# Hybrid transformer layer over streamed weights with split float32r matmuls

A Trainium2 kernel in Tile, and a series of changes to it. Each change is traced through the code, then its result is given.

`Stream` loads weight chunks over the sync queue into `wraw` tiles and splits each piece into a high and a low float32r part, the high on ScalarE and the low on VectorE. `ws.take()` hands the pieces to `linear` strictly in the order of the list `chunks`, and TensorE multiplies them into PSUM groups (`Group`, `Wide`, `Tok`) built from eight `ps` banks. Evacuation, norms, residual updates and activations are mostly tasks of `Sched`, which are emitted between matmul pieces by `S.pump`, or earlier by `S.need` when a consumer requires them. The counters in `S.left` keep the number of live `T4`, `T2`, `T1` and `ps` tiles within their slots, and Tile derives the semaphores from the order in which the instructions are written. The last part runs the `up` and `down` projections in four quarters and sums `down` into the `dacc` tiles before the final norm.

## The inputs

The reference program's inputs, by name, type and shape:

~~~text
x: float32 [1, 256, 2048]
p: float32 [1, 1, 256, 256]
rel_bias: float32 [32, 16]
norm_pre: float32 [1, 2048]
norm_post: float32 [1, 2048]
ple_w_proj: float32 [1, 256, 2048]
ple_w_gate: float32 [1, 2048, 2048]
a_w_in: float32 [1, 2048, 4096]
a_conv_w: float32 [1, 4, 2048]
a_conv_b: float32 [1, 2048]
a_w_r: float32 [1, 8, 256, 256]
a_b_r: float32 [1, 8, 256]
a_w_i: float32 [1, 8, 256, 256]
a_b_i: float32 [1, 8, 256]
a_lam: float32 [1, 2048]
a_w_out: float32 [1, 2048, 2048]
b_w_in: float32 [0, 2048, 10240]
b_w_out: float32 [0, 1024, 2048]
c_w_in: float32 [0, 2048, 7216]
c_cmp_pos_k: float32 [0, 32, 128]
c_cmp_w1_k: float32 [0, 4096, 512]
c_cmp_w2_k: float32 [0, 512, 128]
c_cmp_pos_v: float32 [0, 32, 128]
c_cmp_w1_v: float32 [0, 4096, 512]
c_cmp_w2_v: float32 [0, 512, 128]
c_w_out: float32 [0, 2048, 2048]
norm_gains_2: float32 [1, 4, 2048]
w_in_2: float32 [1, 2048, 6736]
pool_w_2: float32 [1, 4, 256, 256]
pool_scale_2: float32 [1, 1024]
conv_w_2: float32 [1, 3, 1024]
rel_bias_2: float32 [32, 8]
w_branch_2: float32 [1, 3, 1024, 2048]
w_gate_2: float32 [1, 2048, 6144]
b_gate_2: float32 [1, 3, 2048]
w_out_2: float32 [1, 2048, 2048]
w_up_2: float32 [1, 2048, 8192]
w_down_2: float32 [1, 8192, 2048]
~~~

## The kernel

This version passes the check below. Parts that the changes do not touch are left out, as marked.

~~~python
import math
from contextlib import ExitStack
import numpy as np
import concourse.bass as bass
import concourse.tile as tile
from concourse import mybir
from concourse._compat import with_exitstack
F32 = mybir.dt.float32
F32R = mybir.dt.float32r
AF = mybir.ActivationFunctionType
ALU = mybir.AluOpType
AX = mybir.AxisListType
P = 128
T = 256
D = 2048
KT = D // P
EPS = 1e-6
NHEAD = 8
TOPK = 64
FLT_MASKED = -3.0e38
FLT_TAKEN = -3.4e38
NEG = -1.0e30
_VEC = {}
_NV = 0
for _n, _w in (("g_pre", 16), ("g_post", 16), ("cw", 64), ("cb", 16), ("br", 16), ("bi", 16),
               ("lam", 16), ("g0", 16), ("g1", 16), ("g2", 16), ("g3", 16), ("ps", 8),
               ("cw2", 24)):
    _VEC[_n] = _NV
    _NV += _w
_POOL_FIX = 16
_ATT_GROUPS = 5
class Stream:
    def __init__(self, nc, pool, chunks, raw_bufs, hl_bufs):
        self.nc, self.pool = nc, pool
        self.chunks = chunks
        self.raw_bufs, self.hl_bufs = raw_bufs, hl_bufs
        self.pieces = [(c, p) for c, (_, n) in enumerate(chunks) for p in range(n)]
        self.raw, self.hl = {}, {}
        self.loaded = self.hi_done = self.lo_done = self.used = 0
    def load(self, parts=1, after_first=None):
        if self.loaded >= len(self.chunks):
            return
        ap, _ = self.chunks[self.loaded]
        t = self.pool.tile([P, 2048], F32, tag="wraw", bufs=self.raw_bufs, name=f"wraw{self.loaded}")
        w = ap.shape[1] // parts
        for i in range(parts):
            self.nc.sync.dma_start(t[:, i * w:(i + 1) * w], ap[:, i * w:(i + 1) * w])
            if after_first and i == 0:
                after_first()
        self.raw[self.loaded] = t
        self.loaded += 1
    def piece(self, i):
        c, p = self.pieces[i]
        ap, n = self.chunks[c]
        w = ap.shape[1] // n
        return c, p == n - 1, w, self.raw[c][:, p * w:(p + 1) * w]
    def split_hi(self):
        i = self.hi_done
        if i >= len(self.pieces):
            return 0.0
        _, _, w, src = self.piece(i)
        hi = self.pool.tile([P, 1024], F32R, tag="whi", bufs=self.hl_bufs, name=f"whi{i}")
        lo = self.pool.tile([P, 1024], F32R, tag="wlo", bufs=self.hl_bufs, name=f"wlo{i}")
        self.hl[i] = (hi[:, :w], lo[:, :w])
        self.nc.scalar.activation(hi[:, :w], src, AF.Copy)
        self.hi_done += 1
        return w / 1024
    def split_lo(self):
        i = self.lo_done
        if i >= self.hi_done:
            return 0.0
        c, last, w, src = self.piece(i)
        hi, lo = self.hl[i]
        self.nc.vector.tensor_tensor(lo, src, hi.bitcast(F32), op=ALU.subtract)
        self.lo_done += 1
        if last:
            del self.raw[c]
            self.load()
        return w / 1024
    def split(self):
        self.split_hi()
        self.split_lo()
    def split_first(self, parts):
        _, _, w, src = self.piece(0)
        hi = self.pool.tile([P, 1024], F32R, tag="whi", bufs=self.hl_bufs, name="whi0")
        lo = self.pool.tile([P, 1024], F32R, tag="wlo", bufs=self.hl_bufs, name="wlo0")
# ... lines 87 to 92 left out
    def take(self):
        while self.lo_done <= self.used:
            self.split_lo()
        hl = self.hl.pop(self.used)
        self.used += 1
        return hl
class Task:
    __slots__ = ("eng", "cost", "fn", "deps", "done", "take", "free")
    def __init__(self, eng, cost, fn, deps, take, free):
        self.eng, self.cost, self.fn, self.done = eng, cost, fn, None
        self.deps = [x for x in deps if x is not None]
        self.take, self.free = take or {}, free or {}
class Sched:
    LAG = {"PE": 3}
    def __init__(self, bufs):
        self.q, self.now = [], 0
        self.room = {"ACT": 0.0, "DVE": 0.0, "POOL": 0.0, "PE": 0.0}
        self.left = dict(bufs)
    def add(self, eng, cost, fn, *deps, take=None, free=None):
        t = Task(eng, cost, fn, deps, take, free)
        self.q.append(t)
        return t
    def take(self, tag):
        self.left[tag] -= 1
        assert self.left[tag] >= 0, tag
    def free(self, **tags):
        for tag, n in tags.items():
            self.left[tag] += n
    def make_room(self, **tags):
        for tag, n in tags.items():
            while self.left[tag] < n:
                self.need(next(t for t in self.q if tag in t.free))
# ... lines 125 to 132 left out
    def need(self, *ts):
        for t in ts:
            if t is not None and t.done is None:
                self.need(*t.deps)
                self.emit(t)
    def ready(self, t):
        for x in t.deps:
            if x.done is None:
# ... lines 141 to 144 left out
        return all(self.left[tag] >= n for tag, n in t.take.items())
    def pump(self, us, **used):
        self.now += 1
        for e in self.room:
            self.room[e] = min(self.room[e] + us - used.get(e, 0.0), us)
        for t in list(self.q):
            if t.done is None and self.room[t.eng] > 0 and self.ready(t):
                self.emit(t)
    def flush(self):
        while self.q:
            self.need(self.q[0])
@with_exitstack
def tile_kernel(ctx: ExitStack, tc: tile.TileContext, d):
    nc = tc.nc
    ctx.enter_context(tc.manual_schedule())
    sb = ctx.enter_context(tc.tile_pool(name="sb", bufs=1))
    pp = ctx.enter_context(tc.tile_pool(name="pp", bufs=8, space=bass.MemoryType.PSUM))
# ... lines 162 to 164 left out
    def nm(s):
        uid[0] += 1
        return f"{s}_{uid[0]}"
    S = Sched({"T4": T4_BUFS, "T2": T2_BUFS, "T1": T1_BUFS, "ps": 8})
    def t4(dt=F32, n="t4"):
        S.take("T4")
        return sb.tile([P, 4, T], dt, tag="T4", bufs=T4_BUFS, name=nm(n))
    def t2(dt=F32, n="t2"):
        S.take("T2")
        return sb.tile([P, 2, T], dt, tag="T2", bufs=T2_BUFS, name=nm(n))
    def t1(n="t1"):
        S.take("T1")
        return sb.tile([P, T], F32, tag="T1", bufs=T1_BUFS, name=nm(n))
    def small(w, n):
        return sb.tile([P, w], F32, tag=f"small{w}", bufs=6, name=nm(n))
    def bank():
        S.take("ps")
        return pp.tile([P, 2, T], F32, tag="ps", bufs=8, name=nm("ps"))
    def A(cost, fn, *deps, **bufs):
        return S.add("ACT", cost, fn, *deps, **bufs)
    def Dv(cost, fn, *deps, **bufs):
        return S.add("DVE", cost, fn, *deps, **bufs)
    def Pe(cost, fn, *deps, **bufs):
        return S.add("PE", cost, fn, *deps, **bufs)
    T4 = {i: dict(T4=i) for i in range(5)}
    PS = {i: dict(ps=i) for i in range(5)}
    chunks = []
    def add(name, lo=0, hi=None, pieces=2):
        for i in range(lo, d[name].shape[0] if hi is None else hi):
            chunks.append((d[name][i], pieces))
    for i in range(4):
        add("a_in", i, i + 1)
# ... lines 197 to 216 left out
    add("pool_w")
    add("conv_in", 8)
    for n in range(3):
        for g in range(4):
            add("gate", (n * 4 + g) * 4, (n * 4 + g) * 4 + 4)
            add("branch", (n * 4 + g) * 2, (n * 4 + g) * 2 + 2)
    add("w_out")
    for q in range(4):
        add("up", 16 * q, 16 * q + 16)
        add("down", 16 * q, 16 * q + 16)
    RAW_BUFS, HL_BUFS = 3, 5
    ws = Stream(nc, sb, chunks, RAW_BUFS, HL_BUFS)
    vec = sb.tile([P, _NV], F32, name="vec")
    cst = sb.tile([P, 4 * _POOL_FIX + 2 * P], F32, name="cst")
    X = sb.tile([P, KT, T], F32, name="X")
    nc.sync.dma_start(vec, d["vec"])
    nc.sync.dma_start(X[:, 0:2, :], d["xT"][:, 0:2, :])
    ws.load(4, lambda: nc.sync.dma_start(X[:, 2:4, :], d["xT"][:, 2:4, :]))
    ws.load(2)
    nc.sync.dma_start(X[:, 4:8, :], d["xT"][:, 4:8, :])
    ws.load(2)
    nc.sync.dma_start(X[:, 8:12, :], d["xT"][:, 8:12, :])
    nc.sync.dma_start(X[:, 12:16, :], d["xT"][:, 12:16, :])
    nc.sync.dma_start(cst, d["cst"])
    pool_fix = cst[:, 0:4 * _POOL_FIX]
    ident = cst[:, 4 * _POOL_FIX:4 * _POOL_FIX + P]
    tri = cst[:, 4 * _POOL_FIX + P:4 * _POOL_FIX + 2 * P]
    def V(name, j, n=1):
        c = _VEC[name] + j
        return vec[:, c:c + n]
    one = sb.tile([P, 1], F32, name="one")
    pool.memset(one, 1.0)
    eps = sb.tile([P, 1], F32, name="eps")
    pool.memset(eps, EPS)
    def table(fn):
        act.activation(small(1, "tbl"), one, fn)
    table(AF.Sqrt)
    zero = sb.tile([P, 2 * T], mybir.dt.bfloat16, name="zero")
    dve.memset(zero, 0.0)
    def warm(n):
        b = bank()
        for _ in range(n):
            pe.matmul(b, zero[:, :P], zero, start=True, stop=True)
        S.free(ps=1)
    warm(9)
    class Group:
        def __init__(self, n):
            self.n = n
            S.make_room(ps=(n + 1) // 2)
            self.banks = [bank() for _ in range((n + 1) // 2)]
            self.begun = set()
        def ps(self, m):
            return self.banks[m // 2][:, m % 2, :]
        def mm(self, m, lhsT, rhs, stop):
            b = m // 2
            pe.matmul(self.ps(m), lhsT, rhs, start=b not in self.begun, stop=stop,
                      skip_group_check=True)
            self.begun.add(b)
        def mac(self, m, wh, wl, xh, xl, stop=False):
            self.mm(m, wh, xh, False)
            self.mm(m, wh, xl, False)
            self.mm(m, wl, xh, stop)
    class Wide:
        def __init__(self, n):
            self.n = n
            S.make_room(ps=n)
            self.banks = [bank() for _ in range(n)]
            self.begun = set()
        def mac(self, m, wh, wl, xhl, stop=False):
            pe.matmul(self.banks[m], wh, xhl, start=m not in self.begun, stop=False, skip_group_check=True)
            pe.matmul(self.banks[m][:, 0, :], wl, xhl[:, 0, :], start=False, stop=stop, skip_group_check=True)
            self.begun.add(m)
        def merged(self, box, name, *deps):
            def right():
                box[name] = t4(n=f"m{name}")
                for m in range(self.n):
                    act.activation(box[name][:, m, :], self.banks[m][:, 1, :], AF.Copy)
            def left():
                for m in range(self.n):
                    dve.tensor_tensor(box[name][:, m, :], box[name][:, m, :], self.banks[m][:, 0, :], op=ALU.add)
            return Dv(1.4, left, A(1.5, right, *deps, take=T4[1]), free=PS[self.n])
    class Tok:
        def __init__(self):
            S.make_room(ps=2)
            self.n = 4
            self.banks = [bank() for _ in range(2)]
            self.begun = set()
        def ps(self, t):
            return self.banks[t].rearrange("p a b -> p (a b)")
        def mac(self, t, wh, wl, xh, xl, stop=False):
            ts = slice(t * P, (t + 1) * P)
            o = self.ps(t)
            pe.matmul(o, xh[:, ts], wh, start=t not in self.begun, stop=False)
            pe.matmul(o, xh[:, ts], wl, start=False, stop=False)
            pe.matmul(o, xl[:, ts], wh, start=False, stop=stop)
            self.begun.add(t)
    def half(ap, t):
        return ap.rearrange("p a b -> p (a b)")[:, t * 512:(t + 1) * 512]
    def spread_row(row, lo, w):
        return bass.AP(tensor=row.tensor, offset=row.offset + lo, ap=[[0, P], [1, w]])
    def pumped(tiles):
        l = ws.split_lo()
        h = ws.split_hi()
        us = tiles * 0.3275
        S.pump(us, ACT=0.95 * h, DVE=1.13 * l, PE=us - 0.7)
    def linear(grp, kts, rhs, pieces, last_kt, before=None):
        kts = list(kts)
        per = len(kts) // pieces
        for p in range(pieces):
            hi, lo = ws.take()
            for a in range(per):
                kt = kts[p * per + a]
                x = rhs(kt)
                if isinstance(grp, Tok):
                    c = slice(a * 512, (a + 1) * 512)
                    for t in range(2):
                        grp.mac(t, hi[:, c], lo[:, c], *x[:2], kt == last_kt)
                    continue
                if isinstance(grp, Wide):
                    x = (x[2],)
                else:
                    x = x[:2]
                for m in range(grp.n):
                    c = (a * grp.n + m) * P
                    grp.mac(m, hi[:, c:c + P], lo[:, c:c + P], *x, kt == last_kt)
            if before is not None:
                before(kts[p * per])
            pumped(per * grp.n)
    def full(grp, rhs, n=KT):
        for c in range(n // 4):
            linear(grp, range(4 * c, 4 * c + 4), rhs, 2, n - 1)
    def full_by_bank(grp, rhs, evac, n=KT):
        for c in range(n // 4 - 1):
            linear(grp, range(4 * c, 4 * c + 4), rhs, 2, n - 1)
        S.flush()
        hl = [ws.take(), ws.take()]
        for b in range(2):
            for a in range(4):
                hi, lo = hl[a // 2]
                xh, xl = rhs(n - 4 + a)[:2]
                for m in (2 * b, 2 * b + 1):
                    c = (a % 2 * grp.n + m) * P
                    grp.mac(m, hi[:, c:c + P], lo[:, c:c + P], xh, xl, a == 3)
            evac(b)
    def rhs_of(h, ready=None):
        def get(k):
            if ready is not None:
                S.need(ready[k // 4])
            return h[:, 0, k, :], h[:, 1, k, :], h[:, :, k, :]
        return get
    def hl16(n):
        return sb.tile([P, 2, KT, T], F32R, tag="B32", bufs=2, name=n)
    def bc(ap, n):
        return ap[:, None, :].to_broadcast([P, n, T])
    def q4(h, n):
        return h[:, 0, 4 * n:4 * n + 4, :], h[:, 1, 4 * n:4 * n + 4, :]
    def hi_of(h, x):
        act.activation(h, x, AF.Copy)
    def lo_of(l, x, h):
        dve.tensor_tensor(l, x, h.bitcast(F32), op=ALU.subtract)
    def split_tasks(get, *deps, free=None):
        a = A(0.95, lambda: hi_of(get()[0], get()[2]), *deps)
        return Dv(1.13, lambda: lo_of(get()[1], get()[2], get()[0]), a, free=free)
    def hi_scaled(h, k, src, gname):
        act.activation(h[:, 0, k, :], src, AF.Copy, scale=V(gname, k))
    def lo_scaled(h, k, src, gname):
        dve.scalar_tensor_tensor(h[:, 1, k, :], src, V(gname, k), h[:, 0, k, :].bitcast(F32),
                                 op0=ALU.mult, op1=ALU.subtract)
    def scaled_tasks(h, k0, src, gname, *deps):
        def hi():
            for i in range(4):
                hi_scaled(h, k0 + i, src[:, i, :], gname)
        def lo():
            for i in range(4):
                lo_scaled(h, k0 + i, src[:, i, :], gname)
        return Dv(1.6, lo, A(1.6, hi, *deps))
    def scale_banks(dst, grp, r):
        for b in range(2):
            dve.tensor_tensor(dst[:, 2 * b:2 * b + 2, :], grp.banks[b], bc(r, 2), op=ALU.mult)
    class Norm:
        def __init__(self):
            self.acc = sb.tile([P, T], F32, tag="nacc", bufs=1, name=nm("nacc"))
            self.last = None
            self.n = 0
        def fold(self, sq):
            dve.tensor_tensor(sq[:, 0:2, :], sq[:, 0:2, :], sq[:, 2:4, :], op=ALU.add)
            if self.n == 0:
                dve.tensor_tensor(self.acc, sq[:, 0, :], sq[:, 1, :], op=ALU.add)
            else:
                dve.tensor_tensor(sq[:, 0, :], sq[:, 0, :], sq[:, 1, :], op=ALU.add)
                dve.tensor_tensor(self.acc, self.acc, sq[:, 0, :], op=ALU.add)
            self.n += 1
        def fold2(self, sq):
            dve.tensor_tensor(sq[:, 0, :], sq[:, 0, :], sq[:, 1, :], op=ALU.add)
            dve.tensor_tensor(self.acc, self.acc, sq[:, 0, :], op=ALU.add)
        def tasks(self, srcs, *deps):
            box = []
            def sq():
                box.append(t4(n="sq"))
                w = 4 // len(srcs)
                for i, s in enumerate(srcs):
                    act.activation(box[0][:, w * i:w * i + w, :], s, AF.Square)
            a = A(1.0, sq, *deps, take=T4[1])
            self.last = Dv(1.3, lambda: self.fold(box[0]), a, self.last, free=T4[1])
            return a
        def rstd(self, extra=(), wait=True, fill=(), idle=(0, 0)):
            box = {}
            def sums(ts, first, last):
                for i, s in enumerate(ts):
                    for b in range(2):
                        pe.matmul(box["bk"][:, 0, b:b + 1], s[:, b * P:(b + 1) * P], one,
                                  start=first and i == 0 and b == 0, stop=last and i == len(ts) - 1,
                                  skip_group_check=True)
            def total():
                if "bk" not in box:
                    box["bk"] = bank()
                    sums([self.acc], True, not extra)
                sums(extra, False, True)
                box["ps"] = box["bk"][:, 0, :2]
            def root():
                box["w"] = small(2, "w")
                act.activation(box["w"], box["ps"], AF.Sqrt, scale=1.0 / D, bias=eps)
            def newton():
                v, w = small(2, "v"), box["w"]
                self.c = small(2, "c")
                dve.tensor_scalar(v, box["ps"], 1.0 / D, EPS, op0=ALU.mult, op1=ALU.add)
                dve.reciprocal(w, w)
                dve.scalar_tensor_tensor(v, v, -0.5, w, op0=ALU.mult, op1=ALU.mult)
                dve.tensor_tensor(v, v, w, op=ALU.mult)
                dve.scalar_tensor_tensor(self.c, v, 1.5, w, op0=ALU.add, op1=ALU.mult)
            def spread():
                box["pr"] = box["bk"][:, 1, :]
                for b in range(2):
                    pe.transpose(box["pr"][:, b * P:(b + 1) * P],
                                 self.c[:, b:b + 1].to_broadcast([P, P]), ident)
            def copy():
                self.r = sb.tile([P, T], F32, tag="R", bufs=2, name=nm("R"))
                dve.tensor_copy(self.r, box["pr"])
            t = A(0.3, root, Pe(0.3, total, self.last, take=PS[1]))
            n = Dv(1.0, newton, t)
            sp = Pe(0.5, spread, n)
            t = Dv(0.3, copy, sp, free=PS[1])
            if wait:
                S.need(n)
                for f in fill:
                    f()
                if idle[0]:
                    warm(idle[0])
                S.need(sp)
                if idle[1]:
                    warm(idle[1])
                self.pr = box["pr"]
            return t
    U = hl16("U")
    Y = hl16("Y")
    norm = Norm()
    def u_split(i):
        hi_scaled(U, i, X[:, i, :], "g_pre")
        lo_scaled(U, i, X[:, i, :], "g_pre")
# ... lines 476 to 490 left out
    sp4 = sb.tile([P, 16], F32, name="sp4")
    sp8 = sb.tile([P, 16], F32, name="sp8")
# ... lines 493 to 495 left out
        def s1():
            act.activation(e, lam, AF.Abs)
            act.activation(e, e, AF.Exp, scale=-1.0)
# ... lines 499 to 504 left out
        def s3():
            for c in (13, 11, 9, 7, 5, 3):
                dve.tensor_tensor(h, h, z2, op=ALU.mult)
                dve.tensor_scalar(h, h, 1.0 / c, None, op0=ALU.add)
# ... lines 509 to 522 left out
    def xb_done(m, grp):
        box = {}
        def scale():
            box["xb"], box["xc"] = t4(n="xb"), t4(n="xc")
            scale_banks(box["xb"], grp, n0.r)
        def tap3(i):
            f = 4 * m + i
            act.activation(box["xc"][:, i, :], box["xb"][:, i, :], AF.Identity,
                           scale=V("cw", 48 + f), bias=V("cb", f))
        def taps(i):
            f = 4 * m + i
            xc, xb = box["xc"], box["xb"]
            for j in (2, 1, 0):
                s = 3 - j
                dve.scalar_tensor_tensor(xc[:, i, s:], xb[:, i, :T - s], V("cw", 16 * j + f),
                                         xc[:, i, s:], op0=ALU.mult, op1=ALU.add)
        def hl():
            box["h"], box["l"] = t4(F32R, "xch"), t4(F32R, "xcl")
            hi_of(box["h"], box["xc"])
# ... lines 542 to 548 left out
        def scale():
            box["g"] = t4(n="g")
            scale_banks(box["g"], grp, n0.r)
        def sig():
            box["s"] = t4(n="gs")
            act.activation(box["s"], box["g"], AF.Sigmoid)
        def silu():
            dve.tensor_tensor(box["g"], box["g"], box["s"], op=ALU.mult)
# ... lines 557 to 559 left out
    def ri(m):
# ... lines 561 to 583 left out
        def root():
            box["s"] = t4(n="s")
            act.activation(box["s"], box["r"], AF.Sqrt)
        def tt(o, x, y):
            dve.tensor_tensor(box[o], box[x], box[y], op=ALU.mult)
        def scan():
            for f in range(4):
                dve.tensor_tensor_scan(box["s"][:, f, :], box["a"][:, f, :], box["i"][:, f, :], 0.0,
                                       op0=ALU.mult, op1=ALU.add)
        def one_a(o):
            dve.scalar_tensor_tensor(box[o], box["a"], 1.0, box[o], op0=ALU.add, op1=ALU.mult)
        def decay():
            dve.tensor_scalar(box["a"], box["r"], -1.0, 1.0, op0=ALU.mult, op1=ALU.add)
# ... lines 597 to 607 left out
        y_ready[m] = split_tasks(lambda: (*q4(Y, m), box["s"]), d7, free=T4[1])
    def ahead(k):
        u_split(k + 4)
        u_split(k + 5)
    for m in range(4):
        grp = Group(4)
        if m == 0:
            grp_g = Group(4)
            for c in range(4):
                linear(grp, range(4 * c, 4 * c + 4), rhsU, 2, KT - 1, ahead if c in (1, 2) else None)
                linear(grp_g, range(4 * c, 4 * c + 4), rhsU, 2, KT - 1)
            r_done[0] = norm.rstd(wait=False)
            sp_done[0] = softplus()
            xb_done(0, grp)
# ... lines 622 to 636 left out
    def scaled_copy(n, grp, gname):
        yg[n] = t4(n="yg")
        for i in range(4):
            act.activation(yg[n][:, i, :], grp.ps(i), AF.Copy, scale=V(gname, 4 * n + i))
    def out_done(n, grp, gname):
        a = norm.tasks(grp.banks)
        A(1.6, lambda: scaled_copy(n, grp, gname), a, take=T4[1], free=PS[2])
    def out_last(rhs, fill=(None, None), idle=(0, 0)):
# ... lines 645 to 659 left out
        return grp, t
    def res_mul(n, r):
        dve.tensor_tensor(yg[n], yg[n], bc(r, 4), op=ALU.mult)
    def res_add(n):
        xs = X[:, 4 * n:4 * n + 4, :]
        dve.tensor_tensor(xs, xs, yg[n], op=ALU.add)
        S.free(T4=1)
# ... lines 667 to 679 left out
    H = hl16("H")
# ... lines 681 to 694 left out
    def h_hi(n):
        hi_of(q4(H, n)[0], X[:, 4 * n:4 * n + 4, :])
    def h_lo(n):
        lo_of(q4(H, n)[1], X[:, 4 * n:4 * n + 4, :], q4(H, n)[0])
# ... lines 699 to 731 left out
    G = hl16("G")
# ... lines 733 to 737 left out
        def sig():
            act.activation(box["s"], box["s"], AF.Sigmoid)
        def upd():
            dve.tensor_tensor(box["s"], box["s"], pls[n], op=ALU.mult)
            dve.tensor_tensor(xs, xs, box["s"], op=ALU.add)
# ... lines 743 to 753 left out
    kiT = sb.tile([P, T], F32, name="kiT")
    kv = [None]
    wi = sb.tile([P, 2, 16], F32, name="wi")
# ... lines 757 to 773 left out
    def att_group(i0, n):
        g = Group(n)
        full(g, rhsG)
        if r2_done[0] is None:
            A(1.28, lambda: table(AF.Sqrt))
            r2_done[0] = n2.rstd(wait=False)
        def evac(m):
            dve.tensor_tensor(att_dst(i0 + m), g.ps(m), n2.r, op=ALU.mult)
# ... lines 782 to 806 left out
    def wi_done():
        for b in range(2):
            dve.tensor_scalar(wi[:, b, :], vb[b][:, T:272], n2.c[:, b:b + 1], 0.25,
                              op0=ALU.mult, op1=ALU.mult)
    v_ready = A(0.9, v_done, att_ready[9], take=T4[1])
    wi_ready = Dv(0.3, wi_done, v_ready, free=PS[2])
    sc = [sb.tile([P, P], F32, name="sc0"), sb.tile([P, T], F32, name="sc1")]
    msk = sc
    NK = (P, T)
# ... lines 816 to 825 left out
        def relu():
            box["rl"] = t2(n="rl").rearrange("p a b -> p (a b)")
            act.activation(box["rl"][:, :T + P], box["ps"][:, :T + P], AF.Relu)
# ... lines 829 to 838 left out
    def causal():
        dve.tensor_tensor(sc[0], sc[0], tri, op=ALU.add)
        dve.tensor_tensor(sc[1][:, P:], sc[1][:, P:], tri, op=ALU.add)
    def topk_round(b):
        m8 = small(8, "m8")
        dve.max(m8, sc[b])
        dve.match_replace(sc[b], m8, sc[b], FLT_TAKEN)
    def masks():
        for b in range(2):
            dve.tensor_scalar(sc[b], sc[b], -3.2e38, NEG, op0=ALU.is_gt, op1=ALU.mult)
        causal()
# ... lines 850 to 858 left out
    def band(g):
        bias[g] = t4(n="bias")
        nc.scalar.dma_start(bias[g], d["rel"][g])
    AH, AL = [None, None], [None, None]
    def attention(g, after):
# ... lines 864 to 877 left out
        def logits(b, hp):
            nk = NK[b]
            o = st[b][:, 2 * hp:2 * hp + 2, :nk]
            dve.scalar_tensor_tensor(o, st["ps", b, hp][:, :, :nk], P ** -0.5, o, op0=ALU.mult, op1=ALU.add)
        def maxes(b):
            mx = st["mx", b] = small(4, "mx")
            dve.reduce_max(mx, st[b][:, :, :NK[b]], axis=AX.X)
            dve.tensor_scalar(mx, mx, -1.0, None, op0=ALU.mult)
        def exps(b):
            for h in range(4):
                o = st[b][:, h, :NK[b]]
                act.activation(o, o, AF.Exp, bias=st["mx", b][:, h:h + 1])
        def sums(b):
            sm = st["sm", b] = small(4, "sm")
            dve.reduce_sum(sm, st[b][:, :, :NK[b]], axis=AX.X)
            dve.reciprocal(sm, sm)
        def norms(b):
            for h in range(4):
                o = st[b][:, h, :NK[b]]
                dve.tensor_scalar(o, o, st["sm", b][:, h:h + 1], None, op0=ALU.mult)
# ... lines 898 to 906 left out
        def p0(hp):
            if hp == 0:
                st["p0"] = t4(n="p0")
            act.activation(st["p0"][:, 2 * hp:2 * hp + 2, :], st["t", hp][0], AF.Copy)
        def p1(hp):
            if hp == 0:
                S.take("T2")
                st["p1"] = sb.tile([P, 4, P], F32, tag="T2", bufs=T2_BUFS, name=nm("p1"))
# ... lines 915 to 928 left out
        def out_l(hp):
            hs = slice(2 * hp, 2 * hp + 2)
            lo_of(AL[g][:, hs, :], st["o", hp], AH[g][:, hs, :])
# ... lines 932 to 958 left out
    YS = hl16("YS")
# ... lines 960 to 962 left out
        def scale():
            box["u"], box["s"], box["q"] = t4(n="pu"), t4(n="pws"), t4(n="pq")
            scale_banks(box["u"], grp, n2.r)
# ... lines 966 to 983 left out
        def hi():
            dhl[n] = (t4(F32R, "dh"), t4(F32R, "dl"))
            hi_of(dhl[n][0], box["u"])
# ... lines 987 to 1009 left out
                def y_hi(g=g, grp=grp):
                    for m in range(2):
                        act.activation(YS[:, 0, 2 * g + m, :], grp.ps(m), AF.Copy, scale=V("ps", 2 * g + m))
# ... lines 1013 to 1028 left out
        def tap2():
            box["y"] = t1("yc")
            act.activation(box["y"], box["z"], AF.Copy, scale=V("cw2", 16 + m))
# ... lines 1032 to 1037 left out
        def gate():
            dve.tensor_tensor(box["z"], grp.ps(2), n2.r, op=ALU.mult)
            dve.tensor_tensor(box["y"], box["y"], box["z"], op=ALU.mult)
        def hi():
            hi_of(YS[:, 0, 8 + m, :], box["y"])
        def lo():
            lo_of(YS[:, 1, 8 + m, :], box["y"], YS[:, 0, 8 + m, :])
# ... lines 1045 to 1069 left out
        def load():
            box["b"] = t2(n="bg").rearrange("p a b -> p (a b)")
            nc.scalar.dma_start(box["b"], spread_row(d["bg"], n * D + g * 512, 512))
# ... lines 1073 to 1077 left out
        def sig():
            act.activation(box["s"], box["s"], AF.Sigmoid)
# ... lines 1080 to 1088 left out
        def plus():
            dve.tensor_tensor(acc[g], acc[g], box["s"], op=ALU.add)
# ... lines 1091 to 1104 left out
        def dst(i, b):
            return q4(M[0], g)[i][:, 2 * b:2 * b + 2, :]
        def hi():
            for b in range(2):
                hi_of(dst(0, b), box[b])
        def lo():
            for b in range(2):
                lo_of(dst(1, b), box[b], dst(0, b))
# ... lines 1113 to 1124 left out
    S.free(T4=4)
    norm = Norm()
    def out_wide(n, grp, gname):
        def scale():
            for i in range(4):
                act.activation(yg[n][:, i, :], yg[n][:, i, :], AF.Copy, scale=V(gname, 4 * n + i))
        v = grp.merged(yg, n)
        def sq():
            sqs.append(t4(n="sq"))
            act.activation(sqs[-1], yg[n], AF.Square)
        sqs = []
        a = A(1.0, sq, v, take=T4[1])
        norm.last = Dv(1.3, lambda: norm.fold(sqs[0]), a, norm.last, free=T4[1])
        A(1.6, scale, a)
    rhsM = rhs_of(M[0], m_ready)
    for n in range(4):
        if n == 3:
            A(1.28, lambda: table(AF.Sqrt))
            g, r_copy = out_last(rhsM, idle=(3, 7))
            break
        g = Wide(4)
        full(g, rhsM)
        out_wide(n, g, "g1")
    N = hl16("N")
    n3, norm = norm, Norm()
    def up(n, what):
        for i in range(4):
            (hi_scaled if what == "hi" else lo_scaled)(N, 4 * n + i, X[:, 4 * n + i, :], "g2")
    for b in range(2):
        hs, xs = slice(2 * b, 2 * b + 2), X[:, 2 * b:2 * b + 2, :]
        dve.tensor_tensor(yg[0][:, hs, :], yg[0][:, hs, :], bc(n3.pr, 2), op=ALU.mult)
        dve.tensor_tensor(xs, xs, yg[0][:, hs, :], op=ALU.add)
        for i in range(2 * b, 2 * b + 2):
            hi_scaled(N, i, X[:, i, :], "g2")
        if b == 0:
            S.need(r_copy)
        for i in range(2 * b, 2 * b + 2):
            lo_scaled(N, i, X[:, i, :], "g2")
    S.free(T4=1)
    pumped(8)
    res_mul(1, n3.r)
    res_add(1)
    up(1, "hi")
    scaled_copy(3, g, "g1")
    S.free(ps=2)
    res_mul(2, n3.r)
    up(1, "lo")
    res_add(2)
    def late(n, *deps):
        return Dv(1.6, lambda: up(n, "lo"), A(1.6, lambda: up(n, "hi"), *deps))
    n_ready = {0: None, 1: None, 2: late(2)}
    n_ready[3] = late(3, Dv(2.3, lambda: (res_mul(3, n3.r), res_add(3))))
    for n in range(4):
        norm.tasks([X[:, 4 * n:4 * n + 4, :]], n_ready[3])
    rhsN = rhs_of(N, n_ready)
    r4_done, n4 = [None], norm
    dacc, dacc_t = {}, {}
    ssq = [sb.tile([P, 4], F32, name=f"ssq{t}") for t in range(2)]
    gains, gains_ready = [], []
    def up_done(n, g, HD, ready):
        box = {}
        def rel():
            dve.scalar_tensor_tensor(box["t"], box["t"], 0.0, bc(n4.r, 4), op0=ALU.max, op1=ALU.mult)
        def sqr():
            act.activation(box["t"], box["t"], AF.Square)
        ready[n] = split_tasks(lambda: (*q4(HD, n), box["t"]), A(0.95, sqr, Dv(1.2, rel, r4_done[0], g.merged(box, "t"))),
                               free=T4[1])
    def x_half(n, t):
        return half(X[:, 4 * n:4 * n + 4, :], t)
    def turn(n):
        box = []
        def tr():
            for t in range(2):
                box.append(bank())
                o = box[t].rearrange("p a b -> p (a b)")
                for k in range(4):
                    pe.transpose(o[:, k * P:(k + 1) * P], X[:, 4 * n + k, t * P:(t + 1) * P], ident)
        def back():
            for t in range(2):
                act.activation(x_half(n, t), box[t].rearrange("p a b -> p (a b)"), AF.Copy)
        return A(1.2, back, Pe(1.0, tr, r4_done[0], n_ready[3], take=PS[2]), free=PS[2])
    def load_gains():
        for i in range(2):
            gains.append(sb.tile([P, 4, T], F32, tag="T4", bufs=T4_BUFS, name=f"g3_{i}"))
            nc.sync.dma_start(gains[i].rearrange("p a b -> p (a b)"), spread_row(d["g3"], i * 1024, 1024))
    def square(n, t):
        act.activation(sqd, half(dacc[n], t), AF.Square, accum_out=ssq[t][:, n:n + 1])
    def gain(n, t):
        dve.tensor_tensor(half(dacc[n], t), half(dacc[n], t), half(gains[n // 2], n % 2), op=ALU.mult)
    def down_done(q, n, g):
        def first():
            dacc[n] = t4(n="dacc")
            for t in range(2):
                act.activation(half(dacc[n], t), g.ps(t), AF.Copy)
        def more():
            for t in range(2):
                dve.tensor_tensor(half(dacc[n], t), half(dacc[n], t), g.ps(t), op=ALU.add)
        if q == 0:
            dacc_t[n] = A(1.2, first, take=T4[1], free=PS[2])
            return
        dacc_t[n] = Dv(1.3, more, dacc_t[n], free=PS[2])
        if q == 3:
            t = A(1.4, lambda: [square(n, t) for t in range(2)], dacc_t[n])
            Dv(1.3, lambda: [gain(n, t) for t in range(2)], t, gains_ready[0])
    sqd = sb.tile([P, 512], F32, tag="nacc", bufs=1, name="sqd")
    for q in range(4):
        HD = hl16(f"HD{q}")
        ready = {}
        for n in range(4):
            g = Wide(4)
            full(g, rhsN)
            if r4_done[0] is None:
                A(1.28, lambda: table(AF.Sqrt))
                r4_done[0] = norm.rstd(wait=False)
            up_done(n, g, HD, ready)
        if q == 0:
            for n in range(4):
                turn(n)
        if q == 2:
            gains_ready.append(A(0.1, load_gains, take=T4[2]))
        rh = rhs_of(HD, ready)
        for n in range(4):
            if q == 3 and n == 3:
                break
            g = Tok()
            full(g, rh)
            down_done(q, n, g)
    A(1.28, lambda: table(AF.Sqrt))
    g = Tok()
    for c in range(3):
        linear(g, range(4 * c, 4 * c + 4), rh, 2, KT - 1)
    S.flush()
    hl = [ws.take(), ws.take()]
    def finish(t):
        o = half(dacc[3], t)
# ... lines 1260 to 1263 left out
        dve.reduce_sum(s, ssq[t], axis=AX.X)
        act.activation(w, s, AF.Sqrt, scale=1.0 / D, bias=eps)
        dve.tensor_scalar(v, s, 1.0 / D, EPS, op0=ALU.mult, op1=ALU.add)
        dve.reciprocal(w, w)
# ... lines 1268 to 1270 left out
        for n in range(4):
            xs = x_half(n, t)
            dve.scalar_tensor_tensor(xs, half(dacc[n], t), r, xs, op0=ALU.mult, op1=ALU.add)
            eng = nc.sync if n % 2 else nc.scalar
            eng.dma_start(d["out"][t * P:(t + 1) * P, n * 512:(n + 1) * 512], xs)
    for t in range(2):
        for a in range(4):
            hi, lo = hl[a // 2]
            c = slice(a % 2 * 512, (a % 2 + 1) * 512)
            g.mac(t, hi[:, c], lo[:, c], *rh(KT - 4 + a)[:2], a == 3)
        finish(t)
def _kchunks(w, groups, kper=4):
    k = w.shape[0] // P
    out = []
    for cols in groups:
        a = np.concatenate([w[:, c:c + P] for c in cols], axis=1)
        a = a.reshape(k // kper, kper, P, len(cols) * P).transpose(0, 2, 1, 3)
        out.append(a.reshape(k // kper, P, kper * len(cols) * P))
    return np.ascontiguousarray(np.concatenate(out, axis=0))
def _fours(m, base=0):
    return [[base + (4 * g + i) * P for i in range(4)] for g in range(m // (4 * P))]
def _featT(a):
    t, f = a.shape
    return np.ascontiguousarray(a.T.reshape(f // P, P, t).transpose(1, 0, 2))
def _cols(v):
    return v.reshape(-1, P).T
def _bucket(dist):
    n = np.maximum(dist, 0)
    nf = np.maximum(n, 1).astype(np.float32)
    large = 16 + (np.log(nf / 16) / math.log(8) * 16).astype(np.int32)
    return np.where(n < 16, n, np.minimum(large, 31))
def _pack(i):
# ... lines 1303 to 1306 left out
    g = i["norm_gains_2"][0]
    vecs = [i["norm_pre"][0], i["norm_post"][0], i["a_conv_w"][0].reshape(-1), i["a_conv_b"][0],
            i["a_b_r"][0].reshape(-1), i["a_b_i"][0].reshape(-1), i["a_lam"][0], g[0], g[1], g[2], g[3],
            i["pool_scale_2"][0], i["conv_w_2"][0].reshape(-1)]
    a["vec"] = np.ascontiguousarray(np.concatenate([_cols(v) for v in vecs], axis=1))
    w = i["a_w_in"][0]
    order = []
    for m in range(4):
        order += [[(4 * m + t) * P for t in range(4)], [D + (4 * m + t) * P for t in range(4)]]
    a["a_in"] = _kchunks(w, order)
    ri = np.concatenate([i["a_w_r"][0], i["a_w_i"][0]], axis=2)
    ri = ri.reshape(4, 2, 2, P, 512).transpose(0, 3, 1, 2, 4)
    a["a_ri"] = np.ascontiguousarray(ri.reshape(4, P, 2048))
    a["a_out"] = _kchunks(i["a_w_out"][0], _fours(D))
    w = i["ple_w_proj"][0].reshape(2, P, 2, 2, 512).transpose(2, 1, 3, 0, 4)
    a["ple_proj"] = np.ascontiguousarray(w.reshape(2, P, 2048))
    a["ple_gate"] = _kchunks(i["ple_w_gate"][0], _fours(D))
    w = i["w_in_2"][0]
    o_pool, o_u, o_c, o_b, o_q, o_k, o_v, o_qi, o_ki, o_wi = np.cumsum(
        [0, 1024, 1024, 1024, 1024, 1024, 256, 256, 1024, 64]).tolist()
    ki2 = np.concatenate([w[:, o_ki:o_ki + 64]] * 2, axis=1)
    att = np.concatenate([ki2, w[:, o_qi:o_qi + 1024], w[:, o_k:o_k + 256], w[:, o_q:o_q + 1024]], axis=1)
    a["att"] = _kchunks(att, _fours(2048))
    a["att3"] = _kchunks(att, [[16 * P, 17 * P, 18 * P]])
    vw = np.concatenate([w[:, o_v:o_v + 256], w[:, o_wi:o_wi + 16]], axis=1)
    vw = vw.reshape(4, 4, P, 272).transpose(0, 2, 1, 3)
    a["vwi"] = np.ascontiguousarray(vw.reshape(4, P, 4 * 272))
    a["pool_in"] = _kchunks(w, _fours(1024, o_pool))
    pw = i["pool_w_2"][0].reshape(4, 2, P, 256).transpose(2, 0, 1, 3)
    a["pool_w"] = np.ascontiguousarray(pw.reshape(1, P, 2048))
    a["conv_in"] = _kchunks(w, [[o_u + m * P, o_c + m * P, o_b + m * P] for m in range(8)])
    a["gate"] = _kchunks(i["w_gate_2"][0], _fours(3 * D))
    a["branch"] = np.concatenate([_kchunks(i["w_branch_2"][0, n], _fours(D)) for n in range(3)])
    a["w_out"] = _kchunks(i["w_out_2"][0], _fours(D))
    a["up"] = _kchunks(i["w_up_2"][0], _fours(4 * D))
    w = i["w_down_2"][0]
    a["down"] = np.concatenate([_kchunks(w[q * D:(q + 1) * D], _fours(D)) for q in range(4)])
    t = np.arange(_POOL_FIX)
    fix = np.concatenate([w_ / np.minimum(t + 1, w_) for w_ in (2, 4, 8, 16)])
    tri = np.where(np.arange(P)[None, :] <= np.arange(P)[:, None], 0.0, FLT_MASKED)
    a["cst"] = np.concatenate([np.broadcast_to(fix, (P, 4 * _POOL_FIX)), np.eye(P), tri],
                              axis=1).astype(np.float32)
    rel = i["rel_bias_2"][_bucket(P + np.arange(P)[:, None] - np.arange(T)[None, :])]
    a["rel"] = np.ascontiguousarray(rel.reshape(P, T, 2, 4).transpose(2, 0, 3, 1))
    a["bg"] = np.ascontiguousarray(i["b_gate_2"][0].reshape(1, 3 * D))
    a["g3"] = np.ascontiguousarray(g[3].reshape(1, D))
    return a
def kernel(**inputs):
    import concourse.bacc as bacc
    from concourse.bass_utils import run_bass_kernel_spmd as run
    arrays = _pack({k: np.asarray(v) for k, v in inputs.items()})
    nc = bacc.Bacc("TRN2", target_bir_lowering=False, num_devices=1)
    d, feed = {}, {}
    for name, v in arrays.items():
        feed[f"in_{name}"] = v
        d[name] = nc.dram_tensor(f"in_{name}", v.shape, F32, kind="ExternalInput").ap()
    d["out"] = nc.dram_tensor("outT", (T, D), F32, kind="ExternalOutput").ap()
    with tile.TileContext(nc) as tc:
        tile_kernel(tc, d)
    r = run(nc, [feed], core_ids=[0])
    o = r.results[0]["outT"]
    return np.ascontiguousarray(o.reshape(1, T, D))
~~~

## The check

Each version is built for the chip and then run in the instruction-level simulator with its race detector on. The run must end, and the outputs must be finite and agree with the reference within bounds. A version can fail by a data race (a PSUM bank conflict among them), a semaphore race, a deadlock, NaN or inf, wrong values, a read of memory that it has not written, or a refusal by the build. The simulator fills memory that was never written with NaN and refuses most reads of bytes that still belong to an earlier tile. Tile gives a tile its slot at its first write; tiles of one tag take their slots in the order in which the code first writes them, while other ready work may be reordered; a deadlock over slots is found when the kernel is built.

## Change 1, to the kernel above

~~~diff
--- before.py
+++ after.py
@@ -28,7 +28,7 @@
     _VEC[_n] = _NV
     _NV += _w
 _POOL_FIX = 16
-_ATT_GROUPS = 5
+_UP_ORDER = (1, 2, 4, 8)
 class Stream:
     def __init__(self, nc, pool, chunks, raw_bufs, hl_bufs):
         self.nc, self.pool = nc, pool
@@ -319,7 +319,9 @@
         h = ws.split_hi()
         us = tiles * 0.3275
         S.pump(us, ACT=0.95 * h, DVE=1.13 * l, PE=us - 0.7)
-    def linear(grp, kts, rhs, pieces, last_kt, before=None):
+    def tile_of(w, i, r):
+        return w[:, i // r * r * P + i % r:(i // r + 1) * r * P:r]
+    def linear(grp, kts, rhs, pieces, last_kt, before=None, order=1):
         kts = list(kts)
         per = len(kts) // pieces
         for p in range(pieces):
@@ -337,14 +339,13 @@
                 else:
                     x = x[:2]
                 for m in range(grp.n):
-                    c = (a * grp.n + m) * P
-                    grp.mac(m, hi[:, c:c + P], lo[:, c:c + P], *x, kt == last_kt)
+                    grp.mac(m, tile_of(hi, a * grp.n + m, order), tile_of(lo, a * grp.n + m, order), *x, kt == last_kt)
             if before is not None:
                 before(kts[p * per])
             pumped(per * grp.n)
-    def full(grp, rhs, n=KT):
+    def full(grp, rhs, n=KT, order=1):
         for c in range(n // 4):
-            linear(grp, range(4 * c, 4 * c + 4), rhs, 2, n - 1)
+            linear(grp, range(4 * c, 4 * c + 4), rhs, 2, n - 1, order=order)
     def full_by_bank(grp, rhs, evac, n=KT):
         for c in range(n // 4 - 1):
             linear(grp, range(4 * c, 4 * c + 4), rhs, 2, n - 1)
@@ -1232,7 +1233,7 @@
         ready = {}
         for n in range(4):
             g = Wide(4)
-            full(g, rhsN)
+            full(g, rhsN, order=_UP_ORDER[q])
             if r4_done[0] is None:
                 A(1.28, lambda: table(AF.Sqrt))
                 r4_done[0] = norm.rstd(wait=False)
@@ -1287,6 +1288,9 @@
         a = a.reshape(k // kper, kper, P, len(cols) * P).transpose(0, 2, 1, 3)
         out.append(a.reshape(k // kper, P, kper * len(cols) * P))
     return np.ascontiguousarray(np.concatenate(out, axis=0))
+def _interleave(w, r):
+    n, p, c = w.shape
+    return np.ascontiguousarray(w.reshape(n, p, c // (r * P), r, P).transpose(0, 1, 2, 4, 3).reshape(n, p, c))
 def _fours(m, base=0):
     return [[base + (4 * g + i) * P for i in range(4)] for g in range(m // (4 * P))]
 def _featT(a):
~~~

The change makes `linear` slice its stationary tiles through `tile_of`, passes `_UP_ORDER[q]` as the stride for the `up` groups, and defines `_interleave`. Two things are to be checked: whether `tile_of` yields 128 columns inside one piece of `hi` and `lo` for every order, and whether the columns it picks are those that `_pack` stored for that tile in `a["up"]`.

`add("up", 16 * q, 16 * q + 16)` gives each chunk two pieces, and an `up` chunk is 2048 columns wide, so a piece holds 1024 columns, or eight tiles. In `linear`, `a * grp.n + m` runs from 0 to 7. Order 8 slices `i:1024:8`, order 4 takes steps of 4 within 512 columns, and order 2 takes steps of 2 within 256. Each slice has 128 columns and stays inside its piece.

`a["up"] = _kchunks(i["w_up_2"][0], _fours(4 * D))` is untouched and stores every tile as 128 adjacent columns; `_interleave` is defined but not applied to it. For q = 0, order 1 reads the tile as stored. For q = 1, tile 0 reads columns 0, 2, ..., 254, the even columns of tiles 0 and 1, so hidden features no longer match the rows of `down`.

For q = 3, tile 0 reads columns 0, 8, ..., 1016, sixteen from each of eight tiles. Tiles 4 to 7 belong to the next `kt`, yet they meet the activations of the first. All shapes agree, so nothing refuses the build, and three quarters of the hidden layer are wrong.

Verdict: it gives wrong values.

Result: the version gave wrong values.

~~~text
output 0 (1, 256, 2048): relative error 5.380e-01 (under 2e-2 is asked for); farthest at (0, 75, 923): -6.366091728210449 for -1.0421003103256226
~~~

## Change 2, to the kernel above

~~~diff
--- before.py
+++ after.py
@@ -1183,11 +1183,15 @@
     gains, gains_ready = [], []
     def up_done(n, g, HD, ready):
         box = {}
+        merged = g.merged(box, "t")
+        if r4_done[0] is None:
+            A(1.28, lambda: table(AF.Sqrt))
+            r4_done[0] = norm.rstd(wait=False)
         def rel():
             dve.scalar_tensor_tensor(box["t"], box["t"], 0.0, bc(n4.r, 4), op0=ALU.max, op1=ALU.mult)
         def sqr():
             act.activation(box["t"], box["t"], AF.Square)
-        ready[n] = split_tasks(lambda: (*q4(HD, n), box["t"]), A(0.95, sqr, Dv(1.2, rel, r4_done[0], g.merged(box, "t"))),
+        ready[n] = split_tasks(lambda: (*q4(HD, n), box["t"]), A(0.95, sqr, Dv(1.2, rel, r4_done[0], merged)),
                                free=T4[1])
     def x_half(n, t):
         return half(X[:, 4 * n:4 * n + 4, :], t)
@@ -1231,11 +1235,18 @@
         HD = hl16(f"HD{q}")
         ready = {}
         for n in range(4):
-            g = Wide(4)
-            full(g, rhsN)
-            if r4_done[0] is None:
-                A(1.28, lambda: table(AF.Sqrt))
-                r4_done[0] = norm.rstd(wait=False)
+            if q == 0 and n == 0:
+                first = [Wide(4), Wide(4)]
+                for c in range(2):
+                    for g in first:
+                        linear(g, range(4 * c, 4 * c + 4), rhsN, 2, KT - 1)
+            if q == 0 and n < 2:
+                g = first[n]
+                for c in range(2, 4):
+                    linear(g, range(4 * c, 4 * c + 4), rhsN, 2, KT - 1)
+            else:
+                g = Wide(4)
+                full(g, rhsN)
             up_done(n, g, HD, ready)
         if q == 0:
             for n in range(4):
~~~

The change runs the first two `up` groups of `q == 0` together over the first half of the contraction and queues `merged` ahead of `norm.rstd`. Two things are to be checked: whether the pieces from `ws.take()` come in the order in which `first[0]` and `first[1]` consume them, and whether the eight `ps` slots suffice for both `Wide(4)` groups and the bank of `norm.rstd`.

`_kchunks` appends one group of columns after another, and `add("up", 16 * q, 16 * q + 16)` lists the chunks in that order. Chunks 0 to 3 are the four contraction quarters of group 0, and chunks 4 to 7 those of group 1. `ws.take()` pops piece `self.used` and adds one; it knows nothing of groups. Each `linear` call takes two pieces, which is one chunk.

The new loops call `first[0]`, `first[1]`, `first[0]`, `first[1]` for `c` = 0, 0, 1, 1, so these get chunks 0, 1, 2, 3. Then `first[0]` gets chunks 4 and 5, and `first[1]` gets 6 and 7. `first[0]` therefore multiplies k-tiles 4 to 7 by the weights of k-tiles 8 to 11, and its last two quarters by weights of group 1. `first[1]` starts on group 0's chunk 1. Only chunks 0, 6 and 7 meet their own group and rows.

The two `Wide(4)` groups hold eight of eight `ps` slots. `merged` of `first[0]` is queued first, does not depend on `r4_done`, and frees four, so `total` can then take its one. The slots suffice, but two blocks of `HD` hold wrong sums.

Verdict: it gives wrong values.

Result: the version gave wrong values.

~~~text
output 0 (1, 256, 2048): relative error 1.882e-01 (under 2e-2 is asked for); farthest at (0, 105, 638): -1.76719331741333 for 0.35781872272491455
~~~

## Change 3, to the kernel above

~~~diff
--- before.py
+++ after.py
@@ -226,10 +226,10 @@
         add("down", 16 * q, 16 * q + 16)
     RAW_BUFS, HL_BUFS = 3, 5
     ws = Stream(nc, sb, chunks, RAW_BUFS, HL_BUFS)
-    vec = sb.tile([P, _NV], F32, name="vec")
+    vec = sb.tile([P, _NV + 32], F32, name="vec")
     cst = sb.tile([P, 4 * _POOL_FIX + 2 * P], F32, name="cst")
     X = sb.tile([P, KT, T], F32, name="X")
-    nc.sync.dma_start(vec, d["vec"])
+    nc.sync.dma_start(vec[:, :_NV], d["vec"])
     nc.sync.dma_start(X[:, 0:2, :], d["xT"][:, 0:2, :])
     ws.load(4, lambda: nc.sync.dma_start(X[:, 2:4, :], d["xT"][:, 2:4, :]))
     ws.load(2)
@@ -282,10 +282,11 @@
             S.make_room(ps=n)
             self.banks = [bank() for _ in range(n)]
             self.begun = set()
-        def mac(self, m, wh, wl, xhl, stop=False):
+        def mac_hi(self, m, wh, xhl):
             pe.matmul(self.banks[m], wh, xhl, start=m not in self.begun, stop=False, skip_group_check=True)
+            self.begun.add(m)
+        def mac_lo(self, m, wl, xhl, stop=False):
             pe.matmul(self.banks[m][:, 0, :], wl, xhl[:, 0, :], start=False, stop=stop, skip_group_check=True)
-            self.begun.add(m)
         def merged(self, box, name, *deps):
             def right():
                 box[name] = t4(n=f"m{name}")
@@ -314,14 +315,21 @@
         return ap.rearrange("p a b -> p (a b)")[:, t * 512:(t + 1) * 512]
     def spread_row(row, lo, w):
         return bass.AP(tensor=row.tensor, offset=row.offset + lo, ap=[[0, P], [1, w]])
-    def pumped(tiles):
-        l = ws.split_lo()
-        h = ws.split_hi()
+    def pumped(tiles, ahead=4, most=1):
+        l = h = 0.0
+        for _ in range(most):
+            if ws.lo_done < ws.used + ahead:
+                l += ws.split_lo()
+            if ws.hi_done < ws.used + ahead + 1:
+                h += ws.split_hi()
         us = tiles * 0.3275
         S.pump(us, ACT=0.95 * h, DVE=1.13 * l, PE=us - 0.7)
     def linear(grp, kts, rhs, pieces, last_kt, before=None):
         kts = list(kts)
         per = len(kts) // pieces
+        if isinstance(grp, Wide):
+            wide(grp, kts, rhs, per, [ws.take() for _ in range(pieces)], last_kt)
+            return
         for p in range(pieces):
             hi, lo = ws.take()
             for a in range(per):
@@ -332,16 +340,23 @@
                     for t in range(2):
                         grp.mac(t, hi[:, c], lo[:, c], *x[:2], kt == last_kt)
                     continue
-                if isinstance(grp, Wide):
-                    x = (x[2],)
-                else:
-                    x = x[:2]
                 for m in range(grp.n):
                     c = (a * grp.n + m) * P
-                    grp.mac(m, hi[:, c:c + P], lo[:, c:c + P], *x, kt == last_kt)
+                    grp.mac(m, hi[:, c:c + P], lo[:, c:c + P], *x[:2], kt == last_kt)
             if before is not None:
                 before(kts[p * per])
-            pumped(per * grp.n)
+            pumped(per * grp.n, most=2 if isinstance(grp, Tok) else 1)
+    def wide(grp, kts, rhs, per, hl, last_kt):
+        xs = {kt: rhs(kt)[2] for kt in kts}
+        def run(mac, i, *stop):
+            for j, kt in enumerate(kts):
+                for m in range(grp.n):
+                    c = (j % per * grp.n + m) * P
+                    mac(m, hl[j // per][i][:, c:c + P], xs[kt], *[kt == last_kt for _ in stop])
+        run(grp.mac_hi, 0)
+        pumped(per * grp.n, 2)
+        run(grp.mac_lo, 1, True)
+        pumped(per * grp.n, 3)
     def full(grp, rhs, n=KT):
         for c in range(n // 4):
             linear(grp, range(4 * c, 4 * c + 4), rhs, 2, n - 1)
@@ -393,6 +408,12 @@
     def scale_banks(dst, grp, r):
         for b in range(2):
             dve.tensor_tensor(dst[:, 2 * b:2 * b + 2, :], grp.banks[b], bc(r, 2), op=ALU.mult)
+    def scale_tiles(box, name, grp, r):
+        if isinstance(grp, Wide):
+            dve.tensor_tensor(box[name], box[name], bc(r, 4), op=ALU.mult)
+        else:
+            box[name] = t4(n=name)
+            scale_banks(box[name], grp, r)
     class Norm:
         def __init__(self):
             self.acc = sb.tile([P, T], F32, tag="nacc", bufs=1, name=nm("nacc"))
@@ -1183,11 +1204,15 @@
     gains, gains_ready = [], []
     def up_done(n, g, HD, ready):
         box = {}
+        merged = g.merged(box, "t")
+        if r4_done[0] is None:
+            A(1.28, lambda: table(AF.Sqrt))
+            r4_done[0] = norm.rstd(wait=False)
         def rel():
             dve.scalar_tensor_tensor(box["t"], box["t"], 0.0, bc(n4.r, 4), op0=ALU.max, op1=ALU.mult)
         def sqr():
             act.activation(box["t"], box["t"], AF.Square)
-        ready[n] = split_tasks(lambda: (*q4(HD, n), box["t"]), A(0.95, sqr, Dv(1.2, rel, r4_done[0], g.merged(box, "t"))),
+        ready[n] = split_tasks(lambda: (*q4(HD, n), box["t"]), A(0.95, sqr, Dv(1.2, rel, r4_done[0], merged)),
                                free=T4[1])
     def x_half(n, t):
         return half(X[:, 4 * n:4 * n + 4, :], t)
@@ -1231,11 +1256,18 @@
         HD = hl16(f"HD{q}")
         ready = {}
         for n in range(4):
-            g = Wide(4)
-            full(g, rhsN)
-            if r4_done[0] is None:
-                A(1.28, lambda: table(AF.Sqrt))
-                r4_done[0] = norm.rstd(wait=False)
+            if q == 0 and n == 0:
+                first = [Wide(4), Wide(4)]
+                for c in range(2):
+                    for g in first:
+                        linear(g, range(4 * c, 4 * c + 4), rhsN, 2, KT - 1)
+            if q == 0 and n < 2:
+                g = first[n]
+                for c in range(2, 4):
+                    linear(g, range(4 * c, 4 * c + 4), rhsN, 2, KT - 1)
+            else:
+                g = Wide(4)
+                full(g, rhsN)
             up_done(n, g, HD, ready)
         if q == 0:
             for n in range(4):
~~~

The change splits `Wide.mac` into a high pass and a low pass over two pieces, bounds `pumped`, widens `vec`, and interleaves the first two `up` groups. Two things are to be checked: whether the pieces held by `wide` and those split ahead fit the `HL_BUFS` slots of `whi` and `wlo`, and whether `chunks` lists `up` in the order in which `first` consumes it.

`wide` receives `[ws.take() for _ in range(pieces)]`, so it holds pieces `used - 2` and `used - 1`. The following `pumped(per * grp.n, 2)` splits only while `ws.hi_done < ws.used + 3`, so the newest `whi` piece is `used + 2`. That makes five tiles against `HL_BUFS` = 5. The default bound leaves pieces up to `used + 4`, which two takes turn into `used + 2` again. The `wlo` bound is one piece lower, which makes four. After the low pass both held pieces have been read. The slots fit.

`chunks` lists `up` group by group, since `_kchunks` concatenates the groups and `add("up", 16 * q, 16 * q + 16)` keeps that order. Chunks 0 to 3 belong to group 0, chunks 4 to 7 to group 1. `take` pops by `self.used` alone, and one `linear` call uses one chunk.

The alternating loop hands chunks 0 and 2 to `first[0]` and chunks 1 and 3 to `first[1]`; afterwards `first[0]` gets 4 and 5, and `first[1]` gets 6 and 7. `first[0]` thus applies chunk 2 to k-tiles 4 to 7 and group 1's weights to k-tiles 8 to 15, and `first[1]` applies group 0's weights to k-tiles 0 to 7. Both sums are wrong.

Verdict: it gives wrong values.

Result: the version gave wrong values.

~~~text
output 0 (1, 256, 2048): relative error 1.882e-01 (under 2e-2 is asked for); farthest at (0, 105, 638): -1.7671934366226196 for 0.35781872272491455
~~~

## Change 4, to the kernel above

~~~diff
--- before.py
+++ after.py
@@ -28,7 +28,7 @@
     _VEC[_n] = _NV
     _NV += _w
 _POOL_FIX = 16
-_ATT_GROUPS = 5
+_UP_ORDER = (1, 2, 4, 8)
 class Stream:
     def __init__(self, nc, pool, chunks, raw_bufs, hl_bufs):
         self.nc, self.pool = nc, pool
@@ -319,7 +319,9 @@
         h = ws.split_hi()
         us = tiles * 0.3275
         S.pump(us, ACT=0.95 * h, DVE=1.13 * l, PE=us - 0.7)
-    def linear(grp, kts, rhs, pieces, last_kt, before=None):
+    def tile_of(w, i, r):
+        return w[:, i // r * r * P + i % r:(i // r + 1) * r * P:r]
+    def linear(grp, kts, rhs, pieces, last_kt, before=None, order=1):
         kts = list(kts)
         per = len(kts) // pieces
         for p in range(pieces):
@@ -337,14 +339,13 @@
                 else:
                     x = x[:2]
                 for m in range(grp.n):
-                    c = (a * grp.n + m) * P
-                    grp.mac(m, hi[:, c:c + P], lo[:, c:c + P], *x, kt == last_kt)
+                    grp.mac(m, tile_of(hi, a * grp.n + m, order), tile_of(lo, a * grp.n + m, order), *x, kt == last_kt)
             if before is not None:
                 before(kts[p * per])
             pumped(per * grp.n)
-    def full(grp, rhs, n=KT):
+    def full(grp, rhs, n=KT, order=1):
         for c in range(n // 4):
-            linear(grp, range(4 * c, 4 * c + 4), rhs, 2, n - 1)
+            linear(grp, range(4 * c, 4 * c + 4), rhs, 2, n - 1, order=order)
     def full_by_bank(grp, rhs, evac, n=KT):
         for c in range(n // 4 - 1):
             linear(grp, range(4 * c, 4 * c + 4), rhs, 2, n - 1)
@@ -1232,7 +1233,7 @@
         ready = {}
         for n in range(4):
             g = Wide(4)
-            full(g, rhsN)
+            full(g, rhsN, order=_UP_ORDER[q])
             if r4_done[0] is None:
                 A(1.28, lambda: table(AF.Sqrt))
                 r4_done[0] = norm.rstd(wait=False)
@@ -1287,6 +1288,9 @@
         a = a.reshape(k // kper, kper, P, len(cols) * P).transpose(0, 2, 1, 3)
         out.append(a.reshape(k // kper, P, kper * len(cols) * P))
     return np.ascontiguousarray(np.concatenate(out, axis=0))
+def _interleave(w, r):
+    n, p, c = w.shape
+    return np.ascontiguousarray(w.reshape(n, p, c // (r * P), r, P).transpose(0, 1, 2, 4, 3).reshape(n, p, c))
 def _fours(m, base=0):
     return [[base + (4 * g + i) * P for i in range(4)] for g in range(m // (4 * P))]
 def _featT(a):
@@ -1338,7 +1342,8 @@
     a["gate"] = _kchunks(i["w_gate_2"][0], _fours(3 * D))
     a["branch"] = np.concatenate([_kchunks(i["w_branch_2"][0, n], _fours(D)) for n in range(3)])
     a["w_out"] = _kchunks(i["w_out_2"][0], _fours(D))
-    a["up"] = _kchunks(i["w_up_2"][0], _fours(4 * D))
+    w = _kchunks(i["w_up_2"][0], _fours(4 * D))
+    a["up"] = np.concatenate([_interleave(w[16 * q:16 * q + 16], _UP_ORDER[q]) for q in range(4)])
     w = i["w_down_2"][0]
     a["down"] = np.concatenate([_kchunks(w[q * D:(q + 1) * D], _fours(D)) for q in range(4)])
     t = np.arange(_POOL_FIX)
~~~

The change stores each quarter of `a["up"]` with its tiles interleaved by `_UP_ORDER[q]` and reads them in `linear` through strided slices from `tile_of`. Two things are to be checked: whether `_interleave` places each tile's columns exactly where `tile_of` reads them, and whether every block of `order` tiles lies within one piece of `hi` and `lo`.

`_interleave` reshapes the columns to (block, `r`, `P`) and swaps the last two axes, so column `j` of tile `s` in block `b` lands at `b * r * P + j * r + s`. `tile_of(w, i, r)` starts at `i // r * r * P + i % r` and steps by `r`; its element `j` is that same column with `b = i // r` and `s = i % r`. The slice ends at `(i // r + 1) * r * P`, which gives exactly 128 columns. The quarter `w[16 * q:16 * q + 16]` is stored with `_UP_ORDER[q]`, and `full(g, rhsN, order=_UP_ORDER[q])` reads the 16 chunks of the same `q`.

A chunk has 2048 columns and two pieces, so a piece is 1024 columns or eight tiles. The largest block, order 8, is 8 * 128 = 1024 columns and fills one piece; orders 1, 2 and 4 divide eight. Piece 1 starts at tile 8, a multiple of every order, so the local index `a * grp.n + m` keeps the same block phase.

The splits into `hi` and `lo` work element by element and keep the column order. All other callers use `order=1`, for which `tile_of` is the former contiguous slice.

Verdict: it passes the check.

Result: the version passed the check.

## Change 5, to the kernel above

~~~diff
--- before.py
+++ after.py
@@ -1162,18 +1162,12 @@
             lo_scaled(N, i, X[:, i, :], "g2")
     S.free(T4=1)
     pumped(8)
-    res_mul(1, n3.r)
-    res_add(1)
-    up(1, "hi")
     scaled_copy(3, g, "g1")
     S.free(ps=2)
-    res_mul(2, n3.r)
-    up(1, "lo")
-    res_add(2)
-    def late(n, *deps):
-        return Dv(1.6, lambda: up(n, "lo"), A(1.6, lambda: up(n, "hi"), *deps))
-    n_ready = {0: None, 1: None, 2: late(2)}
-    n_ready[3] = late(3, Dv(2.3, lambda: (res_mul(3, n3.r), res_add(3))))
+    n_ready = {0: None}
+    for n in range(1, 4):
+        res = Dv(2.4, lambda n=n: (res_mul(n, n3.r), res_add(n)), n_ready[n - 1])
+        n_ready[n] = Dv(1.6, lambda n=n: up(n, "lo"), A(1.6, lambda n=n: up(n, "hi"), res))
     for n in range(4):
         norm.tasks([X[:, 4 * n:4 * n + 4, :]], n_ready[3])
     rhsN = rhs_of(N, n_ready)
@@ -1183,11 +1177,15 @@
     gains, gains_ready = [], []
     def up_done(n, g, HD, ready):
         box = {}
+        merged = g.merged(box, "t")
+        if r4_done[0] is None:
+            A(1.28, lambda: table(AF.Sqrt))
+            r4_done[0] = norm.rstd(wait=False)
         def rel():
             dve.scalar_tensor_tensor(box["t"], box["t"], 0.0, bc(n4.r, 4), op0=ALU.max, op1=ALU.mult)
         def sqr():
             act.activation(box["t"], box["t"], AF.Square)
-        ready[n] = split_tasks(lambda: (*q4(HD, n), box["t"]), A(0.95, sqr, Dv(1.2, rel, r4_done[0], g.merged(box, "t"))),
+        ready[n] = split_tasks(lambda: (*q4(HD, n), box["t"]), A(0.95, sqr, Dv(1.2, rel, r4_done[0], merged)),
                                free=T4[1])
     def x_half(n, t):
         return half(X[:, 4 * n:4 * n + 4, :], t)
~~~

The change turns the residual updates and splits for blocks 1 to 3 into a chain of queued tasks, runs `scaled_copy(3, g, "g1")` before them, and adds to `up_done` a second guarded `norm.rstd` after `merged`. Two things are to be checked: whether `T4` has slots while `yg[1]`, `yg[2]` and `yg[3]` are all held, and whether `n_ready` orders each write of `X` and `N` before its readers.

`S.free(T4=1)` after the block-0 loop returns the slot of `yg[0]`, and `scaled_copy(3, g, "g1")` takes one for `yg[3]`. Three are then held, `yg[1]` to `yg[3]`, just as `yg[0]` to `yg[2]` were before that line. The tag has at least six slots, since four `dacc` and two `gains` tiles are live together later. `rhsN` calls `S.need(ready[k // 4])` during the first `up` group, so `res_add` for blocks 1 to 3 has returned all three before `merged` of that group is queued.

Each `res` depends on `n_ready[n - 1]`, the high split on `res`, and the low split on the high split; `n_ready[n]` is that low split. `lambda n=n` fixes the block index. `n3.r` exists because `S.need(r_copy)` ran earlier, and `yg[3]` is written before its `res` is emitted. Matmuls on `N` pass through `S.need`. `norm.tasks` and `turn` depend on `n_ready[3]`, which closes over the whole chain, so every read of `X` follows its update.

The loop still fills `r4_done[0]` before calling `up_done`, so the new `if` there never fires, and `rel` still depends on both `r4_done[0]` and `merged`.

Verdict: it passes the check.

Result: the version passed the check.
